# A change to a kernel

A Trainium2 kernel in raw Bass. Each change is traced through the code before it is run; then its result is given, and at the end why.

## The inputs

From the reference program:

~~~python
D_MODEL = 1024
BATCH = 1
SEQ = 512
DEPTH = 2
PLE_DIM = 256
N_EVEN = (DEPTH + 1) // 2
N_ODD = DEPTH // 2
A_WIDTH = D_MODEL // 2
A_GROUPS = 4
A_GROUP_DIM = A_WIDTH // A_GROUPS
A_CHUNK = 128
B_HEADS = 4
B_HEAD_DIM = (D_MODEL // 2) // B_HEADS
B_WIDTH = B_HEADS * B_HEAD_DIM
B_CONV = 4
B_CHUNK = 64
C_HEADS = 8
C_HEAD_DIM = D_MODEL // (2 * C_HEADS)
C_VALUE_DIM = 2 * C_HEAD_DIM
Q_BLOCK = 128
D_FF = 4 * D_MODEL
EVEN_IN = 2 * A_WIDTH + 4 * B_WIDTH + 2 * B_HEADS
NORM_EPS = 1e-6
RES_SCALE = 0.5
CHUNK = 64
CONV_DIM = D_MODEL // 2
CONV_WIDTH = 3
HG_HEADS = 4
HG_DK = 128
HG_DV = (D_MODEL // 2) // HG_HEADS
HG_FDIM = HG_HEADS * HG_DK
HG_WIDTH = HG_HEADS * HG_DV
SB_HEADS = 16
SB_HEAD_DIM = D_MODEL // SB_HEADS
SB_WIDTH = SB_HEADS * SB_HEAD_DIM
D_FF_2 = 4 * D_MODEL
N_EVEN_2 = (DEPTH + 1) // 2
N_ODD_2 = DEPTH // 2
AB_IN = 3 * CONV_DIM + 2 * HG_FDIM + 2 * HG_WIDTH
AB_MIX = CONV_DIM + HG_WIDTH
EPS = 1e-6
_drawn_inputs = setup_inputs
def setup_inputs(seed=0):
    out = dict(first_inputs(seed))
    for name, value in second_inputs(seed + 1).items():
        if name != "x":
            out[name + "_2"] = value
    return out
def setup_inputs(seed=0):
    import zlib
    import numpy as np
    out = dict(_drawn_inputs(seed))
    spreads = {}
    factors = {'gmlp_v_gain': 3.249,
     'attn_q_gain': 2.854,
     'attn_k_gain': 3.046,
     'ln_ple': 4.688,
     'norm_mix_2': 6.713,
     'norm_mlp_2': 46.01,
     'hg_norm_2': 200.0,
     'lb_logits_2': 8.0,
     'q_norm_2': 200.0,
     'k_norm_2': 200.0,
     'w_qkv_2': 8.0,
     'w_out_c_2': 8.0}
    for name, (base, spread) in spreads.items():
        noise = np.random.default_rng([zlib.crc32(name.encode()), seed]).standard_normal(out[name].shape)
        drawn = base * np.exp(spread * noise) if base else spread * noise
        out[name] = __import__('jax').numpy.asarray(drawn.astype(out[name].dtype))
    for name, factor in factors.items():
        out[name] = (out[name] * factor).astype(out[name].dtype)
    return out
~~~

## The kernel

This version passes the check below. Parts that the changes do not touch are left out, as marked.

~~~python
import math
from contextlib import ExitStack
import concourse.bass as bass
from concourse import mybir
F32 = mybir.dt.float32
F32R = mybir.dt.float32r
I32 = mybir.dt.int32
U32 = mybir.dt.uint32
ALU = mybir.AluOpType
ACT = mybir.ActivationFunctionType
AX_X = mybir.AxisListType.X
P = 128
T = 512
# ... lines 14 to 22 left out
class Steps:
    def __init__(self, sem, names, first=0):
        self.sem, self.names, self.n, self.first = sem, list(names), 0, first
        assert len(set(self.names)) == len(self.names)
    def __call__(self, name):
        assert self.names[self.n % len(self.names)] == name, (self.names[self.n % len(self.names)], name)
        self.n += 1
        return self.sem, 1
    def at(self, unit, name):
# ... lines 32 to 37 stand in the diff
    for name, count in [("ln_mix_e", ND), ("ln_mix_o", ND), ("ln_mlp", 2 * ND), ("ln_ple", 2 * ND),
                        ("gmlp_v_gain", 4), ("gdn_out_gain", 1), ("gdn_conv", 48), ("attn_sub_gain", 1),
                        ("attn_q_gain", 1), ("attn_k_gain", 1),
# ... lines 41 to 45 left out
        index[name] = at
        rows.append((name, at, count))
        at += count
    return rows, index, -(-at // P)
def program(nc: bass.Bass, dram, out, upto="end"):
    rows, col, n_tables = vector_rows()
    ctx = ExitStack()
    with ctx:
        def sb(name, shape, dt=F32):
            return ctx.enter_context(nc.sbuf_tensor(name, shape, dt))
        def sem(name):
            return ctx.enter_context(nc.semaphore(name))
        h = sb("h", [P, ND, T])
        x_hi = sb("x_hi", [P, ND, T], F32R)
        x_lo = sb("x_lo", [P, ND, T], F32R)
        m_hi = sb("m_hi", [P, ND, T], F32R)
        m_lo = sb("m_lo", [P, ND, T], F32R)
# ... lines 63 to 74 stand in the diff
        ident_r = sb("ident_r", [P, P], F32R)
        barred = sb("barred", [P, P], F32R)
        level = sb("level", [P, LEVELS, P])
        level0_low = sb("level0_low", [P, P])
        vt = sb("vt", [P, n_tables * P])
        idx = sb("idx", [P, P])
        small = sb("small", [P, 96])
        mod = sb("mod", [P, 96])
        mod_gain = sb("mod_gain", [P, 4 * ND])
        beta_nat = sb("beta_nat", [P, NT, 4])
        g_nat = sb("g_nat", [P, NT, 4])
        gc_nat = sb("gc_nat", [P, NT, 4])
# ... lines 87 to 105 left out
        class Phases:
            def __init__(self, eng, me):
                self.eng, self.me, self.n = eng, me, 0
# ... lines 109 to 153 left out
        arena_start = nc.sbuf_base
# ... lines 155 to 177 left out
        s_xor_t = take([P])
# ... lines 179 to 416 left out
        slot_mark, slot_marked = sb("slot_mark", [P, 2]), sem("slot_marked")
# ... lines 418 to 470 left out
        def cut_mlp(pool, i):
            for c in range(6):
# ... lines 473 to 479 left out
                pool.wait_ge(*std_cut(i, c, "hi"))
# ... lines 481 to 492 left out
        def dense(pe, q, j, hi, lo, rhs_ready=None, ks=range(ND), wide=False, apart=None, passed=None):
# ... lines 494 to 515 left out
        def dense_pair(pe, first, second, hi, lo, rhs_ready, wide=False, within=None, ahead=None, lag=3, within_at=5,
                       passed=None):
# ... lines 518 to 687 left out
        def ada_finish(v, layer):
# ... lines 689 to 693 left out
            nc.vector.tensor_tensor(shift_cut[:, layer, :, 1], shift, shift_cut[:, layer, :, 0].bitcast(F32), ALU.subtract
# ... lines 695 to 700 left out
        def link(ins):
            chain[0] += 1
            ins.then_inc(setup_dve, 1)
# ... lines 704 to 709 stand in the diff
            link(nc.vector.tensor_scalar(ident[:, :], idx[:, :], 0.0, None, ALU.is_equal))
            nc.vector.tensor_copy(small[:, 33:34], ones[:, 0:1]).then_inc(consts_ready, 1)
            link(nc.vector.tensor_scalar(upper[:, :], idx[:, :], 0.0, None, ALU.is_ge))
            link(nc.vector.tensor_scalar(upper_s[:, :], idx[:, :], 0.0, None, ALU.is_gt))
            link(nc.vector.tensor_copy(ident_r[:, :], ident[:, :]))
            nc.vector.tensor_copy(small[:, 33:34], ones[:, 0:1]).then_inc(consts_ready, 1)
            link(nc.vector.tensor_scalar(barred[:, :], upper[:, :], -BIG, None, ALU.mult))
            link(nc.vector.tensor_scalar(lower_s[:, :], idx[:, :], 0.0, None, ALU.is_lt))
# ... lines 718 to 726 left out
            for k in range(ND):
                v.wait_ge(first_hi, k + 1)
                nc.vector.scalar_tensor_tensor(out=x_lo[:, k, :], in0=ps[2 + k % 4][:, :], scalar=vt[:, k:k + 1],
                                               in1=x_hi[:, k, :].bitcast(F32), op0=ALU.mult, op1=ALU.subtract
                                               ).then_inc(first_lo, 1)
        def tables_vector(v):
# ... lines 733 to 741 left out
            nc.vector.tensor_tensor(gates_lo[:, :, :], gates_w[:, :, :], gates_hi[:, :, :].bitcast(F32), ALU.subtract
                                    ).then_inc(gates_split, 1)
        def level_masks(v):
# ... lines 745 to 750 stand in the diff
            for lv in range(LEVELS - 1, 0, -1):
                link(nc.vector.tensor_tensor(level[:, lv, :], level[:, lv, :], level[:, lv - 1, :], ALU.subtract))
# ... lines 753 to 756 left out
        def small_first(v):
# ... lines 758 to 760 left out
            nc.vector.tensor_copy(small[:, 34:35], ones[:, 0:1]).then_inc(for_act, 1)
# ... lines 762 to 766 left out
            nc.vector.tensor_copy(small[:, 35:36], ones[:, 0:1]).then_inc(for_act, 1)
# ... lines 768 to 780 left out
        norm_pe = Steps(sem("norm_pe"), ["sum"], first=1)
        norm_act = Steps(sem("norm_act"), [f"sq{k}" for k in range(ND)] + ["ln", "rstd"], first=1)
        norm_dve = Steps(sem("norm_dve"), [f"acc{k}" for k in range(1, ND - 2)], first=1)
        full_act = Steps(sem("full_act"), [f"hi{k}" for k in range(ND)])
        full_dve = Steps(sem("full_dve"), ["t0", "t1"] + sum(([f"lo{k}", f"t{k + 2}"] for k in range(6)), []) + ["lo6", "lo7"])
        raw_hi, raw_lo, raw_sum = sem("raw_hi"), sem("raw_lo"), sem("raw_sum")
        X, M = (x_hi, x_lo), (m_hi, m_lo)
        RAW_INTO = {1: X, 2: X, 3: M, 4: X, 5: X, 7: X, 9: X}
# ... lines 789 to 806 left out
        def shift_rows(pe, i):
            pe.wait_ge(shift_split, 2 * SHIFTED.index(i) + 2)
            for j in range(2):
                pe.wait_ge(*std_cut(SHIFTED.index(i) + 2, j))
# ... lines 811 to 816 left out
        def shift_turn(pe, i):
            pe.wait_ge(shift_kept, SHIFTED.index(i) + 1)
# ... lines 819 to 836 left out
        def raw_low(v, i, k):
            if i in RAW_INTO:
                hi, lo = RAW_INTO[i]
                v.wait_ge(raw_hi, ND * RAW.index(i) + k + 1)
# ... lines 841 to 848 left out
        def norm_add_last(v, i):
            if i in RAW_INTO:
# ... lines 851 to 856 left out
                v.wait_ge(raw_sum, 2 * RAW.index(i) + 1)
# ... lines 858 to 880 left out
        def norm_tensor(pe, i):
            if i in RAW_INTO:
                pe.wait_ge(raw_sum, 2 * RAW.index(i) + 2)
                nc.tensor.matmul(norm_bank(i)[:, :], ones[:, :], rb[:, 1, :], start=True, stop=True).then_inc(*norm_pe("sum"))
# ... lines 885 to 890 left out
            nc.tensor.matmul(norm_bank(i)[:, :], ones[:, :], sq[:, 0, :], start=False, stop=True).then_inc(*norm_pe("sum"))
            if i >= 6:
                idle_passes(14)
        def norm_root(act, i):
            act.wait_ge(*norm_pe.at(i, "sum"))
# ... lines 896 to 899 left out
        def norm_scalar(act, i):
            if i in SHIFTED:
                act.wait_ge(shift_rowed, SHIFTED.index(i) + 1)
                nc.scalar.activation(shift_row[:, :], ps[6][0:2, 0:2 * P], ACT.Copy).then_inc(shift_kept, 1)
# ... lines 904 to 910 left out
        def full(v, i, k, tiles):
            f = FULL.index(i)
            if k >= 3:
                v.wait_ge(*full_dve.at(f, f"lo{k - 3}"))
            nc.vector.scalar_tensor_tensor(out=full_tile(i, k, tiles), in0=h[:, k, :], scalar=norm_gain(i, k)[0], in1=rs[:, :],
                                           op0=ALU.mult, op1=ALU.mult).then_inc(*full_dve(f"t{k}"))
        def full_low(v, i, k, tiles):
            f = FULL.index(i)
            v.wait_ge(*full_act.at(f, f"hi{k}"))
            if i in SHIFTED:
                v.wait_ge(*raw_passed(i, k))
            nc.vector.scalar_tensor_tensor(out=x_lo[:, k, :], in0=full_tile(i, k, tiles), scalar=norm_gain(i, k)[1],
                                           in1=x_hi[:, k, :].bitcast(F32), op0=ALU.add,
                                           op1=ALU.subtract).then_inc(*full_dve(f"lo{k}"))
            if k + 2 < ND:
                full(v, i, k + 2, tiles)
        def full_high(act, i, k, tiles):
            act.wait_ge(*full_dve.at(FULL.index(i), f"t{k}"))
            if i in SHIFTED:
                act.wait_ge(*raw_passed(i, k))
            nc.scalar.activation(x_hi[:, k, :], full_tile(i, k, tiles), ACT.Identity,
                                 bias=norm_gain(i, k)[1]).then_inc(*full_act(f"hi{k}"))
        def norm_vector(v, i):
            if i in SHIFTED:
                v.wait_ge(shift_turned, SHIFTED.index(i) + 1)
# ... lines 936 to 973 left out
        def half_part(pe, name, half, n, places, mixed=None):
            q, j = quads[name] + half, n // 2
            bank = half_bank(name, half, n)
            hi, lo = M
# ... lines 978 to 1044 left out
        def mlp_tensor(pe, i, norm_before):
# ... lines 1046 to 1074 left out
            def product(hp, what, out, b_hi, b_lo, start=True, stop=True):
                n = place(hp, what)
                pe.wait_ge(*low_cut(i, hp, what))
                hi, lo = half_slot(w_hi, n), half_slot(w_lo, n)
# ... lines 1079 to 1096 left out
            def g_product(hp, c):
# ... lines 1098 to 1105 left out
                hi, lo = half_slot(w_hi, n), half_slot(w_lo, n)
# ... lines 1107 to 1171 left out
        def mlp_scalar(act, i, norm_before, next_norm):
            def std_mid(n):
                act.wait_ge(*std_at(i, f"free{n}"))
                if n >= 2:
                    act.wait_ge(*std_at(i, f"lo{n - 2}"))
                nc.scalar.activation(tt[:, n % 2, :], sq[:, n % 2, :], ACT.Square).then_inc(std_act, 1)
                act.wait_ge(*std_acted(i, "sq", n))
                nc.scalar.activation(m_hi[:, n, :], tt[:, n % 2, :], ACT.Copy).then_inc(std_act, 1)
            def t_high(p):
                act.wait_ge(*t_at(i, f"sum{8 * (p // 2) + 6 + p % 2}"))
                nc.scalar.activation(xt_hi[:, p, :], t_pair(p), ACT.Copy).then_inc(t_act, 1)
            def g_high(hp, c):
# ... lines 1184 to 1187 left out
                nc.scalar.activation(half_slot(w_hi, n), g_half(hp, c), ACT.Copy).then_inc(ml_hi, 1)
            def high(hp, what):
# ... lines 1190 to 1195 left out
                nc.scalar.activation(half_slot(w_hi, n), pair_block(hp, what), ACT.Copy).then_inc(ml_hi, 1)
            def snap(hp, what, dst):
# ... lines 1198 to 1200 left out
                nc.scalar.activation(dst, first_sum[:, FIRST], ACT.Copy).then_inc(ml_snap, 1)
            def pair_mid(hp, which):
# ... lines 1203 to 1208 left out
                act.wait_ge(*(pair_out(i, hp - 1, f"lo{which}") if hp > 1 else std_at(i, "lo5")))
                nc.scalar.activation(tt[:, which, :], sq[:, which, :], ACT.Square).then_inc(ml_act, 1)
                act.wait_ge(*pair_act(i, hp, f"sq{which}"))
                nc.scalar.activation(m_hi[:, mid_tile(hp) + which, :], tt[:, which, :], ACT.Copy).then_inc(ml_act, 1)
# ... lines 1213 to 1292 left out
        def mlp_vector(v, i, layer2, norm_before, next_norm):
            def std_out(n):
# ... lines 1295 to 1301 left out
                elif n < 2:
                    nc.vector.tensor_tensor(relu, bank[:, :], rs[:, :], ALU.mult).then_inc(first_scaled, 1)
                    v.wait_ge(first_scaled, 2 * SHIFTED.index(norm_before) + n + 1)
# ... lines 1305 to 1308 left out
            def std_rest(n):
                v.wait_ge(*std_acted(i, "hi", n))
                nc.vector.tensor_tensor(m_lo[:, n, :], tt[:, n % 2, :], m_hi[:, n, :].bitcast(F32), ALU.subtract
                                        ).then_inc(std_dve, 1)
            def t_sums(two):
# ... lines 1314 to 1317 left out
                for p in pairs:
# ... lines 1319 to 1321 left out
                    nc.vector.tensor_tensor(t[:, T1], t[:, T1], t[:, T3], ALU.subtract).then_inc(t_dve, 1)
                for p in pairs:
                    t = t_pair(p)
                    v.wait_ge(*t_at(i, f"sum{at + p % 2}"))
                    nc.vector.scalar_tensor_tensor(out=t[:, T2], in0=t[:, T2], scalar=shift(2 * p + 1), in1=t[:, T1],
                                                   op0=ALU.add, op1=ALU.subtract).then_inc(t_dve, 1)
                for p in pairs:
                    t = t_pair(p)
                    v.wait_ge(*t_at(i, f"sum{at + 2 + p % 2}"))
                    nc.vector.scalar_tensor_tensor(out=t[:, T4], in0=t[:, T4], scalar=shift(2 * p + 1), in1=t[:, T2],
                                                   op0=ALU.add, op1=ALU.subtract).then_inc(t_dve, 1)
                for p in pairs:
                    t = t_pair(p)
                    nc.vector.scalar_tensor_tensor(out=t[:, T3], in0=t[:, T2], scalar=shift(2 * p), in1=t[:, T3],
                                                   op0=ALU.subtract, op1=ALU.subtract).then_inc(t_dve, 1)
            def t_low(p):
                v.wait_ge(*t_acted(i, "hi", p))
# ... lines 1339 to 1589 left out
        def gmlp_tensor(pe):
            dense_pair(pe, *gmlp_chunks(0), x_hi, x_lo, normed(0), ahead=lambda k: y_turn(pe, k + 4) if k < 4 else None)
            for g in range(4):
# ... lines 1593 to 1603 left out
                nc.tensor.matmul(ps[2][:, :], ones[:, :], gm_v, start=True, stop=True).then_inc(*gmlp_pe("mean"))
# ... lines 1605 to 1608 left out
                nc.tensor.matmul(ps[3][:, :], ones[:, :], sq[:, 0, :], start=True, stop=True).then_inc(*gmlp_pe("var"))
# ... lines 1610 to 1625 left out
                pe.wait_ge(*gmlp_act.at(g, "nat"))
# ... lines 1627 to 1641 left out
        def gmlp_scalar(act):
# ... lines 1643 to 1652 left out
            def high(g):
                act.wait_ge(*gmlp_dve.at(g, "us"))
                nc.scalar.activation(m_hi[:, g, :], tt[:, 0, :], ACT.Copy).then_inc(gm_hi, 1)
            front(0)
            for g in range(4):
# ... lines 1658 to 1672 left out
                nc.scalar.activation(gm_nat.rearrange("p b t -> p (b t)"), ps[4][:, :], ACT.Copy).then_inc(*gmlp_act("nat"))
# ... lines 1674 to 1765 left out
        def gates_raw(act):
            act.wait_ge(*gates_pe.at(0, "logits"))
            nc.scalar.activation(ga_raw[0:8, :], ps[6][0:8, :], ACT.Copy).then_inc(*gates_act("raw"))
# ... lines 1769 to 1824 left out
        delta_out_act = Steps(sem("delta_out_act"), ["o_raw", "o_sq", "o_ln", "o_rs", "o_hi"])
# ... lines 1826 to 1833 left out
        def delta_rows(pe, u):
            pe.wait_ge(*dfront_dve.at(u, "gtri"))
            if u >= 2:
                pe.wait_ge(*delta_out_act.at(u - 2, "o_ln"))
# ... lines 1838 to 1842 left out
        def delta_k_sum(pe, u):
# ... lines 1844 to 1846 left out
            nc.tensor.matmul(ps[6][:, :], ones[:, :], sq[:, 1, :], start=True, stop=True).then_inc(*dfront_pe("k_sum"))
        def delta_q_sum(pe, u):
# ... lines 1849 to 1851 left out
            nc.tensor.matmul(ps[7][:, :], ones[:, :], sq[:, 0, :], start=True, stop=True).then_inc(*dfront_pe("q_sum"))
        def delta_summed(pe, u):
            pe.wait_ge(*delta_out_act.at(u, "o_sq"))
            nc.tensor.matmul(ps[3][:, :], ones[:, :], dl_w, start=True, stop=True).then_inc(delta_o_sum, 1)
# ... lines 1856 to 1967 left out
        def delta_z_raw(act, u):
            act.wait_ge(*done(quads["delta"] + u, 3))
            nc.scalar.activation(dl_z, ps[1][:, :], ACT.Copy).then_inc(bank_free[3], 1)
        def delta_scalar(act):
# ... lines 1972 to 1974 left out
            def o_high(u):
                act.wait_ge(*delta_out_dve.at(u, "o_g"))
                nc.scalar.activation(m_hi[:, 4 + u, :], tt[:, 0, :], ACT.Copy).then_inc(*delta_out_act("o_hi"))
            for u in range(4):
# ... lines 1979 to 1983 left out
                def taken(dst, bank, step, n=T):
                    act.wait_ge(*delta_pe.at(u, {"y": "turn"}.get(step[0], step[0]) + step[1:]))
                    nc.scalar.activation(dst, ps[bank][:, 0:n], ACT.Copy).then_inc(*delta_act(step))
# ... lines 1987 to 2026 left out
                nc.scalar.activation(dl_o, ps[2][:, :], ACT.Copy).then_inc(*delta_out_act("o_raw"))
                act.wait_ge(*delta_out_act.at(u, "o_raw"))
                nc.scalar.activation(dl_w, dl_o, ACT.Square).then_inc(*delta_out_act("o_sq"))
# ... lines 2030 to 2067 left out
        def delta_decays(v, u):
# ... lines 2069 to 2073 left out
            nc.vector.tensor_tensor(kdcol, blocks(ps[2][:, :])[:, :, P - 1:P].rearrange("p b o -> p (b o)"), gccol,
                                    ALU.subtract).then_inc(*dfront_dve("kd_arg"))
# ... lines 2076 to 2084 left out
        def delta_k_normal(v, u):
            v.wait_ge(*dfront_act.at(u, "k_rs"))
            nc.vector.tensor_tensor(dl_k, dl_k, rb[:, 1, :], ALU.mult).then_inc(*dfront_dve("k_n"))
        def delta_q_normal(v, u):
            v.wait_ge(*dfront_act.at(u, "q_rs"))
            nc.vector.scalar_tensor_tensor(out=dl_q, in0=dl_q, scalar=float(P) ** -0.5, in1=rb[:, 0, :],
                                           op0=ALU.mult, op1=ALU.mult).then_inc(*dfront_dve("q_n"))
        def delta_vector(v):
            def gated(u):
                v.wait_ge(*delta_out_act.at(u, "o_rs"))
# ... lines 2095 to 2099 left out
            def rest(u):
                v.wait_ge(*delta_out_act.at(u, "o_hi"))
                nc.vector.tensor_tensor(m_lo[:, 4 + u, :], tt[:, 0, :], m_hi[:, 4 + u, :].bitcast(F32),
                                        ALU.subtract).then_inc(*delta_out_dve("o_lo"))
            for u in range(4):
# ... lines 2105 to 2116 left out
                nc.vector.tensor_tensor(dl_at, ps[4][:, :], dl_dtb, ALU.mult).then_inc(*delta_dve("at"))
# ... lines 2118 to 2171 left out
                for b in range(3):
# ... lines 2173 to 2183 left out
                    nc.vector.tensor_tensor(dl_vn[:, s], dl_u[:, s], ps[4][:, s], ALU.subtract
# ... lines 2185 to 2192 left out
        OUT_BESIDE = {(6, 2): ([(0, range(0, 2))], [(0, range(2, 4))]), (6, 3): ([(1, range(0, 2))], [(1, range(2, 4))]),
                      (7, 0): ([(2, range(4))], [(3, range(4))]), (7, 1): ([(4, range(0, 2))], [(4, range(2, 4))]),
                      (7, 2): ([(5, range(0, 2))], [(5, range(2, 4))]), (7, 3): ([(6, range(4))], [(7, range(4))])}
# ... lines 2196 to 2207 stand in the diff
                return quads[self.quad] + n // 4, n % 4
            def from_raw(self, x, w):
                return self.raw and x != "v" and w < 2
            def part(self, pe, x, w, ks):
                if w >= 8:
                    return
                n = QKV_ORDER.index((x, w))
                q, j = self.chunk(x, w)
                hi, lo = M if self.from_raw(x, w) else X
# ... lines 2217 to 2219 left out
                for k in ks:
                    if self.raw and (x, w) == ("v", 0):
                        pe.wait_ge(*full_dve.at(FULL.index(3), f"lo{k}"))
# ... lines 2223 to 2236 left out
                            (("q", u + 2, range(6, 8)), ("k", u + 2, range(0, 3))),
                            (("k", u + 2, range(3, 6)), ("k", u + 2, range(6, 8))))[i][half]
                self.part(pe, x, w, ks)
# ... lines 2240 to 2260 stand in the diff
                    pe.wait_ge(*self.k_rooted.at(w + 1, "k_ln"))
                else:
# ... lines 2263 to 2269 left out
            def taken(self, act, x, w, buf):
# ... lines 2271 to 2273 left out
                nc.scalar.activation(buf, bank[:, :], ACT.Copy).then_inc(bank_free[j % 4], 1)
# ... lines 2275 to 2280 left out
            def squared(self, act, x, w):
                if w >= 8:
                    return
                buf, root, c = (self.q[w % 2], self.q_rooted, 0) if x == "q" else (self.k[w % 2], self.k_rooted, 1)
                if not self.from_raw(x, w):
# ... lines 2286 to 2291 stand in the diff
                act.wait_ge(self.q_summed, w + 1)
                rsqrt(act, self.q_rooted, w, "q", bank[:, :], rb[:, 0, :], tt[:, 1, :], 1.0 / 64)
            def k_root(self, act, w, bank):
                if w >= 8:
                    return
                act.wait_ge(self.k_summed, w + 1)
                rsqrt(act, self.k_rooted, w, "k", bank[:, :], rb[:, 1, :], tt[:, 2, :], 1.0 / 64)
            def v_natural(self, act, w):
                act.wait_ge(self.v_turned, w + 1)
                nc.scalar.activation(self.nat, self.v_bank(w)[:, :], ACT.Copy).then_inc(self.v_nat, 1)
            def q_normal(self, v, w, gain):
                v.wait_ge(*self.q_rooted.at(w, "q_rs"))
                nc.vector.scalar_tensor_tensor(out=self.q[w % 2], in0=self.q[w % 2], scalar=gain, in1=rb[:, 0, :],
                                               op0=ALU.mult, op1=ALU.mult).then_inc(self.q_n, 1)
            def k_normal(self, v, w, gain):
                v.wait_ge(*self.k_rooted.at(w, "k_rs"))
# ... lines 2308 to 2318 left out
        at_q, at_k = [take([T]) for _ in range(2)], [take([T]) for _ in range(2)]
        at_v, at_nat = take([T]), take([T])
        at_pr = [take([2, T]) for _ in range(3)]
# ... lines 2322 to 2332 stand in the diff
            return at_small[:, c:c + 2]
        def at_bank(u):
            return ps[1] if u < 7 else ps[7]
        def attn_constants():
# ... lines 2337 to 2339 left out
            link(last)
            link(nc.vector.tensor_scalar(at_o, at_bias, 0.0, BIG, ALU.is_lt, ALU.mult))
# ... lines 2342 to 2349 stand in the diff
                if g >= N_ITEMS:
                    return
# ... lines 2352 to 2357 left out
                for r in range(2):
                    half = slice(64 * r, 64 * r + 64)
                    last = nc.tensor.matmul(pair[g % 3][:, r, 0:n], at_q[u % 2][half, b * P:(b + 1) * P],
                                            at_k[u % 2][half, 0:n], start=True, stop=True)
                last.then_inc(at_z, 1)
            def values(u):
                pe.wait_ge(at_kept, NT * u + NT)
                pe.wait_ge(f.v_nat, u + 1)
                if u + 2 < 8:
                    pe.wait_ge(*f.q_rooted.at(u + 2, "q_ln"))
# ... lines 2368 to 2380 left out
            for g in range(N_ITEMS):
# ... lines 2382 to 2392 left out
                if (u, i) == (7, 1):
                    pe.wait_ge(*half_added("out_o", 0, 3))
# ... lines 2395 to 2403 left out
        def attn_scalar(act):
            f = at_front
            def exps(g):
# ... lines 2407 to 2410 left out
                for r in range(2):
                    nc.scalar.activation(at_pr[g % 3][:, r, 0:n], at_pr[g % 3][:, r, 0:n], ACT.Exp,
                                         bias=at_col(g, "max")[:, r:r + 1], accum_out=at_col(g, "sum")[:, r:r + 1]
                                         ).then_inc(at_exp, 1)
            def raw(u):
                act.wait_ge(at_pv, u + 1)
# ... lines 2417 to 2422 stand in the diff
            def o_high(u):
                act.wait_ge(at_o_t, u + 1)
                nc.scalar.activation(m_hi[:, u, :], tt[:, 0, :], ACT.Copy).then_inc(at_o_hi, 1)
# ... lines 2426 to 2442 left out
            for g in range(N_ITEMS):
                u, i, b, n = item(g)
                if i == 0 and u:
                    raw(u - 1)
                if i == 1:
# ... lines 2448 to 2460 stand in the diff
                    o_root(6, ps[1])
                if i == 0:
                    if 0 < u < 7:
                        o_root(u - 1, ps[1])
                    if u < 7:
                        f.taken(act, "v", u, at_v)
                if (u, i) == (6, 1):
# ... lines 2468 to 2473 stand in the diff
        def attn_vector(v):
            f = at_front
            k_gain = vt[:, col["attn_k_gain"]:col["attn_k_gain"] + 1]
            def maxima(g):
# ... lines 2478 to 2484 left out
                nc.vector.scalar_tensor_tensor(out=sloped, in0=at_dist[:, T - n:T].unsqueeze(1).to_broadcast([P, 2, n]),
                                               scalar=0.5 ** (u + 1), in1=pair[g % 3][:, :, 0:n], op0=ALU.mult,
# ... lines 2487 to 2492 stand in the diff
                                               op1=ALU.mult).then_inc(at_o_t, 1)
            def rest(u):
                v.wait_ge(at_o_hi, u + 1)
                nc.vector.tensor_tensor(m_lo[:, u, :], tt[:, 0, :], m_hi[:, u, :].bitcast(F32), ALU.subtract
# ... lines 2497 to 2516 left out
            for g in range(N_ITEMS):
# ... lines 2518 to 2520 left out
                nc.vector.reciprocal(at_col(g, "inv"), at_col(g, "sum")).then_inc(*at_share("inv"))
# ... lines 2522 to 2524 left out
                v.wait_ge(*at_share.at(g, "p0"))
                nc.vector.scalar_tensor_tensor(out=p0, in0=p1, scalar=at_col(g, "lam")[:, 1:2], in1=p0, op0=ALU.mult,
# ... lines 2527 to 2533 stand in the diff
                    turned_o(u - 1)
                if i == 1 and u < 7:
# ... lines 2536 to 2541 stand in the diff
            rest(7)
        arena_at[0] = 0
        st_q, st_k = [take([T]) for _ in range(2)], [take([T]) for _ in range(2)]
        st_v, st_nat = take([T]), take([T])
# ... lines 2546 to 2552 stand in the diff
        st_seen = at_dist
        st_item = Steps(sem("st_item"), ["sp", "sum", "open", "lw"])
# ... lines 2555 to 2557 left out
        def stick_tensor(pe):
            f = st_front
# ... lines 2560 to 2573 left out
            def values(u):
                pe.wait_ge(st_kept, NT * u + NT)
                pe.wait_ge(f.v_nat, u + 1)
                if u + 2 < 8:
                    pe.wait_ge(*f.q_rooted.at(u + 2, "q_ln"))
# ... lines 2579 to 2615 left out
        def stick_scalar(act):
# ... lines 2617 to 2636 left out
            def mixed(u):
                act.wait_ge(st_pv, u + 1)
                nc.scalar.activation(m_hi[:, u, :], pv_bank(u)[:, :], ACT.Copy).then_inc(st_hi, 1)
# ... lines 2640 to 2648 left out
            for g in range(N_ITEMS):
# ... lines 2650 to 2654 left out
                    mixed(u - 1)
                if i == 1:
                    f.k_root(act, u + 1, ps[1])
# ... lines 2658 to 2663 stand in the diff
                    f.q_root(act, u + 2, ps[1])
                soft(g + 2, g if i in (1, 3) else None)
                if (u, i) == (7, 1):
                    f.v_natural(act, 7)
                if i == 0:
                    kept(g)
                if i == 0 and u < 7:
                    f.taken(act, "v", u, st_v)
                if (u, i) == (6, 1):
# ... lines 2673 to 2678 stand in the diff
            k_gain = vt[:, col["k_norm_2"]:col["k_norm_2"] + 1]
            def rest(u):
                v.wait_ge(st_hi, u + 1)
                nc.vector.tensor_tensor(m_lo[:, u, :], pv_bank(u)[:, :], m_hi[:, u, :].bitcast(F32), ALU.subtract
# ... lines 2683 to 2687 left out
            for g in range(N_ITEMS):
# ... lines 2689 to 2699 left out
                last.then_inc(*st_item("sum"))
                for n_out in out_ends(*divmod(g - 1, NT), 1):
                    add_half(v, "out_c", 0, n_out, gate_col(1, 0, n_out))
                if i == 1 and 0 < u < 7:
# ... lines 2704 to 2711 stand in the diff
                nc.vector.tensor_tensor(buf[:, :, n - P:n], buf[:, :, n - P:n],
                                        barred[:, :].bitcast(F32).unsqueeze(1).to_broadcast([P, 2, P]), ALU.add
                                        ).then_inc(*st_item("lw"))
                if (u, i) == (7, 0):
                    rest(6)
                for n_out in out_ends(u, i, 0):
                    add_half(v, "out_c", 0, n_out, gate_col(1, 0, n_out))
            add_half(v, "out_c", 0, 7, gate_col(1, 0, 7))
# ... lines 2720 to 2726 left out
        conv_act = Steps(sem("conv_act"), ["hi"])
        conv_dve = Steps(sem("conv_dve"), ["y0", "y1", "y2", "t", "lo"])
# ... lines 2729 to 2736 left out
        hout_act = Steps(sem("hout_act"), ["o_raw", "o_sq", "o_ln", "o_rs", "o_hi"])
# ... lines 2738 to 2753 left out
        def hgrn_summed(pe, u):
            pe.wait_ge(*hout_act.at(u, "o_sq"))
            nc.tensor.matmul(ps[6][:, :], ones[:, :], sq[:, 0, :], start=True, stop=True).then_inc(hout_sum, 1)
        def hgrn_tensor(pe):
# ... lines 2758 to 2796 left out
            for u in range(4):
                def beside(l):
                    first, n = HGRN_BESIDE[l]
                    for d in range(first, first + n, 2):
                        if u < 3:
                            x = "fgqv"[d // 8]
                            if x == "q" and u:
                                pe.wait_ge(*hout_act.at(u - 1, "o_ln"))
# ... lines 2805 to 2835 left out
                if u:
                    pe.wait_ge(*hout_act.at(u - 1, "o_raw"))
# ... lines 2838 to 2846 left out
        def hgrn_scalar(act):
            def conv(n):
                if n:
                    act.wait_ge(*conv_dve.at(n - 1, "t"))
                for c, buf in enumerate((cv_b, cv_c)):
                    q, j = conv_chunk(n, c)
                    act.wait_ge(*done(q, j))
                    nc.scalar.activation(buf, ps[j % 2][:, :], ACT.Copy).then_inc(bank_free[j], 1)
            def conv_high(n):
                act.wait_ge(*conv_dve.at(n, "t"))
                nc.scalar.activation(m_hi[:, n, :], tt[:, 0, :], ACT.Copy).then_inc(*conv_act("hi"))
# ... lines 2858 to 2870 left out
            def plain(u, x, buf):
                q, j = hgrn_chunk(u, x)
                act.wait_ge(*done(q, j))
                nc.scalar.activation(buf, hgrn_bank(u, x)[:, :], ACT.Copy).then_inc(bank_free[j], 1)
# ... lines 2875 to 2884 left out
            def o_high(u):
                act.wait_ge(*hout_dve.at(u, "o_g"))
                nc.scalar.activation(m_hi[:, 4 + u, :], tt[:, 0, :], ACT.Copy).then_inc(*hout_act("o_hi"))
# ... lines 2888 to 2897 left out
            for u in range(4):
# ... lines 2899 to 2907 left out
                nc.scalar.activation(hg_vn, ps[7][:, :], ACT.Copy).then_inc(*hgrn_act("vn"))
                decay(u, 4)
                act.wait_ge(*hgrn_pe.at(u, "k_turn"))
                nc.scalar.activation(hg_kn, ps[5][:, :], ACT.Copy).then_inc(*hgrn_act("kn"))
# ... lines 2912 to 2923 left out
                nc.scalar.activation(hg_o, ps[2][:, :], ACT.Copy).then_inc(*hout_act("o_raw"))
                act.wait_ge(*hout_act.at(u, "o_raw"))
                nc.scalar.activation(sq[:, 0, :], hg_o, ACT.Square).then_inc(*hout_act("o_sq"))
            o_root(3)
            o_high(3)
        def hgrn_vector(v):
            link(nc.vector.memset(hg_reset, 1.0))
            link(nc.vector.memset(blocks(hg_reset)[:, :, 0:1], 0.0))
            def conv(n):
# ... lines 2933 to 2947 left out
                v.wait_ge(*conv_act.at(n, "hi"))
                nc.vector.tensor_tensor(m_lo[:, n, :], tt[:, 0, :], m_hi[:, n, :].bitcast(F32), ALU.subtract
                                        ).then_inc(*conv_dve("lo"))
# ... lines 2951 to 2998 left out
            def gated(u):
                v.wait_ge(*hout_act.at(u, "o_rs"))
# ... lines 3001 to 3239 left out
~~~

## The check

Each version is built for the chip and then run in the instruction-level simulator with its race detector on. The run must end, and the outputs must be finite and agree with the reference within bounds. A version can fail by a data race, a semaphore race, a deadlock, NaN or inf, wrong values, a read of memory that it has not written, or a refusal by the build. The simulator fills memory that was never written with NaN and refuses most reads of bytes that still belong to an earlier tile.

## Change 1, to the kernel above

~~~diff
--- before.py
+++ after.py
@@ -32,6 +32,16 @@
         return self.sem, (unit - self.first) * len(self.names) + self.names.index(name) + 1
     def before(self, unit):
         return self.sem, unit * len(self.names)
+class Chain:
+    def __init__(self, sem, names, short_names, short):
+        self.sem, self.names, self.short_names, self.short = sem, list(names), list(short_names), set(short)
+    def __call__(self, name):
+        assert name in self.names
+        return self.sem, 1
+    def at(self, unit, name):
+        def names(u):
+            return self.short_names if u in self.short else self.names
+        return self.sem, sum(len(names(u)) for u in range(unit)) + names(unit).index(name) + 1
 def vector_rows():
     rows, at = [], 0
     index = {}
@@ -63,12 +73,18 @@
         w_raw = sb("w_raw", [P, 4, ND, P])
         w_hi = sb("w_hi", [P, 4, ND, P], F32R)
         w_lo = sb("w_lo", [P, 4, ND, P], F32R)
+        sq_start = nc.sbuf_base
         sq = sb("sq", [P, 2, T])
+        sq_rest = nc.alloc_sbuf_tensor_at("sq_rest", [P, 2, T], F32R, offset=sq_start)
         rb = sb("rb", [P, 2, T])
         tt = sb("tt", [P, 3, T])
         ident = sb("ident", [P, P])
+        ones_start = nc.sbuf_base
         ones = sb("ones", [P, P])
+        ones_r = nc.alloc_sbuf_tensor_at("ones_r", [P, P], F32R, offset=ones_start)
+        ones64_start = nc.sbuf_base
         ones64 = sb("ones64", [P, P])
+        ones64_r = nc.alloc_sbuf_tensor_at("ones64_r", [P, P], F32R, offset=ones64_start)
         upper = sb("upper", [P, P])
         upper_s = sb("upper_s", [P, P])
         lower_s = sb("lower_s", [P, P])
@@ -704,6 +720,7 @@
             nc.vector.wait_ge(setup_dve, chain[0])
         def setup_vector(v):
             link(nc.vector.memset(ones[:, :], 1.0))
+            link(nc.vector.tensor_copy(ones_r[:, :], ones[:, :]))
             link(nc.vector.memset(small[:, :], 0.0))
             link(nc.vector.memset(eps_col, EPS))
             v.wait_ge(iota_done, 3)
@@ -745,6 +762,7 @@
             link(nc.vector.tensor_tensor(t_idx, s_idx, t_idx, ALU.bitwise_xor))
             link(nc.vector.tensor_copy(s_xor_t, t_idx))
             link(nc.vector.tensor_scalar(ones64[:, :], s_xor_t, 64.0, None, ALU.is_lt))
+            link(nc.vector.tensor_copy(ones64_r[:, :], ones64[:, :]))
             for lv in range(LEVELS):
                 link(nc.vector.tensor_scalar(level[:, lv, :], s_xor_t, float(2 ** (lv + 1)), None, ALU.is_lt))
         def level_rings(v):
@@ -2196,12 +2214,13 @@
         def out_ends(u, i, place):
             return [n for n, ks in OUT_BESIDE.get((u, i), ([], []))[place] if ks[-1] == 3]
         class Front:
-            def __init__(self, name, out, q, k, v, nat):
+            def __init__(self, name, out, q, k, v, nat, sq_hi):
+                self.sq_hi = sq_hi
                 self.out, self.raw = out, name == "attn"
                 self.quad, self.q, self.k, self.v, self.nat = name, q, k, v, nat
                 self.q_summed, self.k_summed, self.v_turned = (sem(f"{name}_{x}") for x in ("q_sum", "k_sum", "v_turn"))
-                self.q_rooted = Steps(sem(f"{name}_q_root"), ["sq", "q_ln", "q_rs"])
-                self.k_rooted = Steps(sem(f"{name}_k_root"), ["sq", "k_ln", "k_rs"])
+                self.q_rooted = Chain(sem(f"{name}_q_root"), ["sq", "hi", "lo", "q_ln", "q_rs"], ["sq", "q_ln", "q_rs"], range(2))
+                self.k_rooted = Chain(sem(f"{name}_k_root"), ["sq", "hi", "lo", "k_ln", "k_rs"], ["sq", "k_ln", "k_rs"], range(2))
                 self.v_nat, self.q_n, self.k_n = (sem(f"{name}_{x}") for x in ("v_nat", "q_n", "k_n"))
             def chunk(self, x, w):
                 n = QKV_ORDER.index((x, w))
@@ -2240,21 +2259,29 @@
             def q_sum(self, pe, w, bank):
                 if w >= 8:
                     return
-                pe.wait_ge(*self.q_rooted.at(w, "sq"))
+                pe.wait_ge(*self.q_rooted.at(w, "sq" if w < 2 else "lo"))
                 if w == 1:
                     pe.wait_ge(*freed(*self.chunk("k", 0)))
                 if w > 1:
                     pe.wait_ge(self.v_nat, w - 1)
-                nc.tensor.matmul(bank[:, :], ones64[:, :], sq[:, 0, :], start=True, stop=True).then_inc(self.q_summed, 1)
+                if w < 2:
+                    nc.tensor.matmul(bank[:, :], ones64[:, :], sq[:, 0, :], start=True, stop=True).then_inc(self.q_summed, 1)
+                    return
+                nc.tensor.matmul(bank[:, :], ones64_r[:, :], self.sq_hi[0], start=True, stop=False)
+                nc.tensor.matmul(bank[:, :], ones64_r[:, :], sq_rest[:, 0, :], start=False, stop=True).then_inc(self.q_summed, 1)
             def k_sum(self, pe, w, bank, bank_read=None):
                 if w >= 8:
                     return
-                pe.wait_ge(*self.k_rooted.at(w, "sq"))
+                pe.wait_ge(*self.k_rooted.at(w, "sq" if w < 2 else "lo"))
                 if w == 1:
                     pe.wait_ge(*self.q_rooted.at(1, "q_ln"))
                 if w > 1:
                     pe.wait_ge(*bank_read)
-                nc.tensor.matmul(bank[:, :], ones64[:, :], sq[:, 1, :], start=True, stop=True).then_inc(self.k_summed, 1)
+                if w < 2:
+                    nc.tensor.matmul(bank[:, :], ones64[:, :], sq[:, 1, :], start=True, stop=True).then_inc(self.k_summed, 1)
+                    return
+                nc.tensor.matmul(bank[:, :], ones64_r[:, :], self.sq_hi[1], start=True, stop=False)
+                nc.tensor.matmul(bank[:, :], ones64_r[:, :], sq_rest[:, 1, :], start=False, stop=True).then_inc(self.k_summed, 1)
             def v_turn(self, pe, w, bank_read):
                 pe.wait_ge(*freed(*self.chunk("v", w)))
                 if w < 7:
@@ -2286,6 +2313,19 @@
                     self.taken(act, x, w, buf)
                 act.wait_ge(*freed(*self.chunk(x, w)))
                 nc.scalar.activation(sq[:, c, :], buf, ACT.Square).then_inc(*root("sq"))
+            def square_high(self, act, x, w):
+                if w < 2 or w >= 8:
+                    return
+                root, c = (self.q_rooted, 0) if x == "q" else (self.k_rooted, 1)
+                act.wait_ge(*root.at(w, "sq"))
+                nc.scalar.activation(self.sq_hi[c], sq[:, c, :], ACT.Copy).then_inc(*root("hi"))
+            def square_rest(self, v, x, w):
+                if w < 2 or w >= 8:
+                    return
+                root, c = (self.q_rooted, 0) if x == "q" else (self.k_rooted, 1)
+                v.wait_ge(*root.at(w, "hi"))
+                nc.vector.tensor_tensor(sq_rest[:, c, :], sq[:, c, :], self.sq_hi[c].bitcast(F32), ALU.subtract
+                                        ).then_inc(*root("lo"))
             def q_root(self, act, w, bank):
                 if w >= 8:
                     return
@@ -2322,11 +2362,13 @@
         at_w = take([NT, T])
         at_bias, at_o, at_sq, at_rb, at_ln = take([T]), take([T]), take([T]), take([T]), take([T])
         at_small = take([4 * 8])
-        at_front = Front("attn", "out_o", at_q, at_k, at_v, at_nat)
+        at_sq_hi = nc.alloc_sbuf_tensor_at("at_sq_hi", [P, 2, T], F32R, offset=arena_start + 4 * 22 * T)
+        at_sq_rest = nc.alloc_sbuf_tensor_at("at_sq_rest", [P, T], F32R, offset=arena_start + 4 * 18 * T)
+        at_front = Front("attn", "out_o", at_q, at_k, at_v, at_nat, [at_sq_hi[:, c, :] for c in range(2)])
         at_z, at_turn, at_pv, at_o_summed = sem("at_z"), sem("at_turn"), sem("at_pv"), sem("at_o_sum")
         at_max, at_exp, at_kept, at_sloped = sem("at_max"), sem("at_exp"), sem("at_kept"), sem("at_sloped")
         at_share = Steps(sem("at_share"), ["inv", "lam", "p0", "diff"])
-        at_mix = Steps(sem("at_mix"), ["o_raw", "o_sq", "o_ln", "o_rs"])
+        at_mix = Chain(sem("at_mix"), ["o_raw", "o_sq", "hi", "lo", "o_ln", "o_rs"], ["o_raw", "o_sq", "o_ln", "o_rs"], [7])
         at_o_t, at_o_hi, at_o_lo = sem("at_o_t"), sem("at_o_hi"), sem("at_o_lo")
         def at_col(g, what):
             c = 8 * (g % 4) + 2 * ("max", "sum", "inv", "lam").index(what)
@@ -2342,8 +2384,13 @@
             link(nc.vector.tensor_tensor(at_bias, at_bias, at_o, ALU.add))
             link(nc.vector.tensor_scalar(at_dist, at_bias, -1.0, None, ALU.mult))
         def attn_summed(pe, u, bank):
-            pe.wait_ge(*at_mix.at(u, "o_sq"))
-            nc.tensor.matmul(bank[:, :], ones[:, :], at_sq, start=True, stop=True).then_inc(at_o_summed, 1)
+            if u == 7:
+                pe.wait_ge(*at_mix.at(u, "o_sq"))
+                nc.tensor.matmul(bank[:, :], ones[:, :], at_sq, start=True, stop=True).then_inc(at_o_summed, 1)
+                return
+            pe.wait_ge(*at_mix.at(u, "lo"))
+            nc.tensor.matmul(bank[:, :], ones_r[:, :], m_hi[:, 7, :], start=True, stop=False)
+            nc.tensor.matmul(bank[:, :], ones_r[:, :], at_sq_rest[:, :], start=False, stop=True).then_inc(at_o_summed, 1)
         def attn_tensor(pe):
             f = at_front
             def scores(g):
@@ -2417,6 +2464,9 @@
                 nc.scalar.activation(at_o, at_bank(u)[:, :], ACT.Copy).then_inc(*at_mix("o_raw"))
                 act.wait_ge(*at_mix.at(u, "o_raw"))
                 nc.scalar.activation(at_sq, at_o, ACT.Square).then_inc(*at_mix("o_sq"))
+                if u < 7:
+                    act.wait_ge(*at_mix.at(u, "o_sq"))
+                    nc.scalar.activation(m_hi[:, 7, :], at_sq, ACT.Copy).then_inc(*at_mix("hi"))
             def o_root(u, bank):
                 act.wait_ge(at_o_summed, u + 1)
                 rsqrt(act, at_mix, u, "o", bank[:, :], at_rb, at_ln, 1.0 / P)
@@ -2448,13 +2498,15 @@
                     f.k_root(act, u + 1, ps[1])
                 if i == 2:
                     f.squared(act, "q", u + 2)
-                    f.v_natural(act, u)
                 if i == 3:
                     f.q_root(act, u + 2, ps[1])
                 exps(g + 1)
                 act.wait_ge(at_turn, g + 1)
                 nc.scalar.activation(at_w[:, 0:b + 1, b * P:(b + 1) * P],
                                      pair[g % 3][:, 0, 0:n].rearrange("p (k t) -> p k t", t=P), ACT.Copy).then_inc(at_kept, 1)
+                if i == 2:
+                    f.square_high(act, "q", u + 2)
+                    f.v_natural(act, u)
                 if i == (2 if u == 7 else 1) and u:
                     o_high(u - 1)
                 if (u, i) == (7, 1):
@@ -2468,6 +2520,7 @@
                     f.taken(act, "v", 7, sq[:, 0, :])
                 if i == 3:
                     f.squared(act, "k", u + 2)
+                    f.square_high(act, "k", u + 2)
             raw(7)
             o_root(7, ps[6])
             o_high(7)
@@ -2487,6 +2540,10 @@
                                                op1=ALU.add).then_inc(at_sloped, 1)
                 v.wait_ge(at_sloped, g + 1)
                 nc.vector.tensor_reduce(at_col(g, "max"), sloped, AX_X, ALU.max, negate=True).then_inc(at_max, 1)
+            def o_square_rest(u):
+                v.wait_ge(*at_mix.at(u, "hi"))
+                nc.vector.tensor_tensor(at_sq_rest[:, :], at_sq, m_hi[:, 7, :].bitcast(F32), ALU.subtract
+                                        ).then_inc(*at_mix("lo"))
             def turned_o(u):
                 v.wait_ge(*at_mix.at(u, "o_rs"))
                 nc.vector.scalar_tensor_tensor(out=tt[:, 0, :], in0=at_o, scalar=sub_gain, in1=at_rb, op0=ALU.mult,
@@ -2527,7 +2584,11 @@
                                                op1=ALU.add).then_inc(*at_share("diff"))
                 for n_out in out_ends(u, i, 0):
                     add_half(v, "out_o", 0, n_out, 1.0)
+                if i == 0:
+                    f.square_rest(v, "k", u + 1)
                 maxima(g + 2)
+                if i == 0 and u:
+                    o_square_rest(u - 1)
                 if i == 0 and u < 7:
                     f.q_normal(v, u + 1, q_gain_o)
                 if i == (2 if u == 7 else 1) and u:
@@ -2536,6 +2597,8 @@
                     f.k_normal(v, u + 1, k_gain)
                 if i == (3 if u == 7 else 2) and u:
                     rest(u - 1)
+                if i == 2:
+                    f.square_rest(v, "q", u + 2)
                 for n_out in out_ends(u, i, 1):
                     add_half(v, "out_o", 0, n_out, 1.0)
             turned_o(7)
@@ -2546,7 +2609,7 @@
         st_log = [take([2, T]) for _ in range(3)]
         st_sp, st_sum = take([2, T]), take([2, T])
         st_w = take([2 * NT, T]).rearrange("p (r k) t -> p r k t", r=2)
-        st_front = Front("stick", "out_c", st_q, st_k, st_v, st_nat)
+        st_front = Front("stick", "out_c", st_q, st_k, st_v, st_nat, [m_hi[:, 7, :], m_lo[:, 7, :]])
         st_z, st_turn, st_pv = sem("st_z"), sem("st_turn"), sem("st_pv")
         st_soft = Steps(sem("st_soft"), ["abs", "exp", "ln"])
         st_weight, st_kept, st_hi = sem("st_weight"), sem("st_kept"), sem("st_hi")
@@ -2658,6 +2721,7 @@
                 if i == 2:
                     f.squared(act, "q", u + 2)
                     kept(g)
+                    f.square_high(act, "q", u + 2)
                     if u < 7:
                         f.v_natural(act, u)
                 if i == 3:
@@ -2673,6 +2737,7 @@
                     f.taken(act, "v", 7, sq[:, 0, :])
                 if i == 3:
                     f.squared(act, "k", u + 2)
+                    f.square_high(act, "k", u + 2)
             mixed(7)
         def stick_vector(v):
             f = st_front
@@ -2704,8 +2769,12 @@
                     rest(u - 1)
                 if i == 1 and u < 7:
                     f.q_normal(v, u + 1, q_gain_s)
+                if i == 1:
+                    f.square_rest(v, "k", u + 1)
                 if i == 2 and u < 7:
                     f.k_normal(v, u + 1, k_gain)
+                if i == 3:
+                    f.square_rest(v, "q", u + 2)
                 v.wait_ge(*st_item.at(g, "sum"))
                 nc.vector.tensor_tensor(buf, z, total, ALU.subtract).then_inc(*st_item("open"))
                 v.wait_ge(*st_item.at(g, "open"))
~~~

### Trace

1. Hunks in order.
- `Chain`: a step counter with a shorter name list for some units.
- Aliases: `sq_rest` over `sq`, `ones_r` over `ones`, `ones64_r` over `ones64`, all F32R.
- Setup: linked self-copies fill `ones_r` and `ones64_r`.
- `Front`: takes `sq_hi`; `q_rooted` and `k_rooted` become Chains, short for w 0 and 1.
- `q_sum` and `k_sum`: two F32R matmuls for w >= 2.
- `square_high` (ScalarE) and `square_rest` (VectorE) are new.
- Attention: `at_sq_hi` at 22T, `at_sq_rest` at 18T; `at_mix` is a Chain, short for unit 7; `attn_summed` is split for u < 7, with its high part in `m_hi[:, 7, :]`.
- `attn_scalar`: `v_natural` moves behind the kept copy. `attn_vector`: new rest calls.
- Stick: high parts in `m_hi[:, 7, :]` and `m_lo[:, 7, :]`; new calls on both engines.

2. Chain counts. For q_rooted, units 0 and 1 emit 3 each, so unit 2 starts at 6: sq 7, hi 8, lo 9, q_ln 10, q_rs 11. Unit 7 ends at 6 + 6*5 = 36. `square_high` and `square_rest` return for w < 2 and w >= 8, which matches `range(2)`. For `at_mix`, units 0 to 6 give 42, then unit 7 has o_raw 43, o_sq 44, o_ln 45, o_rs 46. `if u < 7` guards "hi", and `o_square_rest(u - 1)` reaches at most 6. Counts agree. `Chain` has no `before`; no printed line calls it on these objects.

3. Is any increment unordered, now that two engines raise one semaphore? ScalarE raises sq, waits for it, and raises hi. VectorE waits for hi and raises lo. TensorE waits for lo and raises q_summed, on which ScalarE waits before q_ln. The next unit's sq comes later on ScalarE: q_root(u+2) is at (u,3), and squared q u+3 is at (u+1,2). For k, root(u+1) is at (u,1) and squared u+2 is at (u,3). `at_mix` follows the same chain. Every value has one producer.

4. Addresses. Lines 2319 to 2322 take q and k 4T, v and nat 2T, pr 6T, w 4T: 16T. Then at_bias is 16T, at_o 17T, at_sq 18T, at_rb 19T, at_ln 20T, and at_small starts at 21T with 32 floats. So 18T is exactly at_sq, and 22T to 24T lies past at_small, if the arena counter was zero at at_q; the reset is in lines left out. The stick takes 4+2+6+4+8 = 24T, so the arena already spans 24T. Could `at_dist` lie there? `st_seen = at_dist` keeps it apart from st_w, which covers 16T to 24T. `sloped` is not printed, but exps reads `at_pr[g % 3]` in place, so it most likely is at_pr.

5. In-place writes. `square_rest` has output and first input at identical addresses. The hazard that the Trainium skill's VectorE page describes is partial overlap under 2x_2P; tensor_tensor never enters that mode, and the overlap here is exact. All operands are SBUF over full partitions, so the start quadrants match.

6. F32R operands: who writes them? `ones_r` and `ones64_r` are written by tensor_copy under the F32R name, each linked, which means incremented and waited. `ones` is copied before the first `consts_ready`. The `sq_rest` and `at_sq_rest` slices are written under those names, and `sq_hi` by ScalarE Copy into F32R. Reads through `bitcast(F32)` are byte views. Stationary 128x128 and moving 512 columns fit one bank, with start True then False. The fp32 readers of `ones` still see 1.0.

7. Is `m_hi[:, 7, :]` live in attention? `from_raw` projections for w 0 and 1 read M. The first write is in raw(0) at (1,0). Before it, ScalarE at (0,1) passed k_root(1), whose sum needs k chunk 1 evacuated; q 1 is rooted before its own later use. Output matmuls beside (6,2) to (7,3) name ks inside 0 to 3 with half 0. The last temporary write is raw(6) at (7,0); its matmul is waited for through at_o_summed before o_high(7) writes the final value.

8. Stick. q's high part goes to m_hi 7 at (0,2) to (5,2), k's to m_lo 7 at (0,3) to (5,3). Rewriting m_hi 7 at (1,2) follows q_root(2) at (0,3), which waited q_summed. m_lo 7 is rewritten at (1,3) after k_root(2) at (1,1). mixed(7) comes after the loop. The front has raw False, so its projections read X. No overlap.

9. Reuse of `sq`. Squared q u+3 overwrites `sq_rest` 0 after q_root(u+2) waited for both matmuls. `taken(act, "v", 7, sq[:, 0, :])` at (6,1) comes after w=7's root at (5,3). For `at_sq`, raw(u) follows o_root(u-1), which waited at_o_summed. at_o is untouched, so `turned_o` reads valid data.

10. Deadlock, stick q. At (u,3) VectorE takes `square_rest(q, u+2)` before "open". hi comes at (u,2) after kept(g), which needs that item's turn. Could q_sum stand before that turn on TensorE? It already waits `v_nat, w - 1` = u+1, raised by `v_natural(u)` after kept(g) in the passing order, so q_sum stands behind the turn. ScalarE's q_root at (u,3) needs lo; VectorE reaches it with soft(u,3), issued at (u,1). No cycle there. For k, hi is at (u-1,3), lo at (u,1), root at (u,1); q_normal needs only q_root from (u-1,3). It closes unless k_sum stands before values(u-1), whose place is not printed.

11. Deadlock, attention k. hi at (u-1,3), lo at (u,0) ahead of `maxima(g + 2)`, root at (u,1). VectorE's diff at (u,0) needs exps(u,0), which ScalarE issued at (u-1,3) before squared k. That closes.

12. Attention q. lo stands at the end of (u,2), after maxima of (u+1,0), so scores of that item must precede q_sum on TensorE. `v_natural(u)` now stands behind `act.wait_ge(at_turn, g + 1)`, so q_sum, which waits v_nat u+1, must follow the turn of (u,2). ScalarE needs q_sum only at (u,3). The TensorE order is in lines 2382 to 2403, left out. The stick's same front tolerates exactly that order, but that does not prove this one.

13. Attention o. raw(u-1) gives hi at (u,0); lo follows maxima(g+2). ScalarE's o_root(u-1) comes after kept(g), for which the turn needs only diff(g), ahead of both. A summed matmul placed before scores(g+2) would cycle; unseen. For u=7, o_root(6) is later than item 0. At (7,2) a TensorE wait on v_nat 8 before the turn would also cycle; none is printed.

14. Precision. High and rest F32R terms with exact ones carry nearly full fp32 sums, so the roots should barely move.

15. Weighing. No printed line gives a race, bad count, bad address or illegal operand. What remains is a possible deadlock from TensorE order in attention at q_sum and attn_summed. The riskiest new access is the high part in `m_hi[:, 7, :]`, closed by o_root's `act.wait_ge(at_o_summed, u + 1)` before the next write. The forecast is a pass.

Verdict before the run: it passes the check (chance of passing: 77 in 100).

### Result

The version read memory that it had not written, or went out of bounds.

~~~text
RuntimeError: Attempt to read data for sbuf tensor ones (id: 19) accessed memory that's potentially conflicting with
  - ones_r_50 (line 84, 
~~~

## Trying a fix

The message, cut after "(line 84, ", refuses a read of `ones`, id 19. Its line 84 is the allocation of `ones_r` in the failing version. `setup_vector` memsets `ones`, then the change's `tensor_copy(ones_r[:, :], ones[:, :])` writes the same bytes under another tensor. Later fp32 reads, such as `small[:, 33:34]` from `ones[:, 0:1]`, still name `ones`; which read stopped is not shown. `ones64` with `ones64_r` repeats it for w < 2. A repair needs one tensor per constant, filled as F32R and viewed as F32 by the old readers. Doing this at the allocation covers left-out readers and takes no space. `ident` can hold the source ones until its own later write. `sq_rest` and `at_sq_rest` differ: their printed readers follow the newest name.

~~~diff
--- before.py
+++ after.py
@@ -80,10 +80,8 @@
         tt = sb("tt", [P, 3, T])
         ident = sb("ident", [P, P])
-        ones_start = nc.sbuf_base
-        ones = sb("ones", [P, P])
-        ones_r = nc.alloc_sbuf_tensor_at("ones_r", [P, P], F32R, offset=ones_start)
-        ones64_start = nc.sbuf_base
-        ones64 = sb("ones64", [P, P])
-        ones64_r = nc.alloc_sbuf_tensor_at("ones64_r", [P, P], F32R, offset=ones64_start)
+        ones_r = sb("ones_r", [P, P], F32R)
+        ones = ones_r[:, :].bitcast(F32)
+        ones64_r = sb("ones64_r", [P, P], F32R)
+        ones64 = ones64_r[:, :].bitcast(F32)
         upper = sb("upper", [P, P])
         upper_s = sb("upper_s", [P, P])
@@ -720,6 +718,6 @@
             nc.vector.wait_ge(setup_dve, chain[0])
         def setup_vector(v):
-            link(nc.vector.memset(ones[:, :], 1.0))
-            link(nc.vector.tensor_copy(ones_r[:, :], ones[:, :]))
+            link(nc.vector.memset(ident[:, :], 1.0))
+            link(nc.vector.tensor_copy(ones_r[:, :], ident[:, :]))
             link(nc.vector.memset(small[:, :], 0.0))
             link(nc.vector.memset(eps_col, EPS))
@@ -762,6 +760,5 @@
             link(nc.vector.tensor_tensor(t_idx, s_idx, t_idx, ALU.bitwise_xor))
             link(nc.vector.tensor_copy(s_xor_t, t_idx))
-            link(nc.vector.tensor_scalar(ones64[:, :], s_xor_t, 64.0, None, ALU.is_lt))
-            link(nc.vector.tensor_copy(ones64_r[:, :], ones64[:, :]))
+            link(nc.vector.tensor_scalar(ones64_r[:, :], s_xor_t, 64.0, None, ALU.is_lt))
             for lv in range(LEVELS):
                 link(nc.vector.tensor_scalar(level[:, lv, :], s_xor_t, float(2 ** (lv + 1)), None, ALU.is_lt))
~~~

Both names of each constant now reach one tensor, so no second owner can take the bytes, and every printed writer produces F32R. The space total is unchanged, and the chain counts its links itself. The views must accept the existing slices, as other bitcast patterns likely do. The larger risk is hidden behind setup: the `sq_rest` and `at_sq_rest` aliases may be refused, or the TensorE order in attention may deadlock. That keeps the chance moderate. Chance of passing: 66 in 100.

The patched version passed the check.

The run confirms that one allocation per constant, with an F32 view, passes, and that the `sq_rest` and `at_sq_rest` aliases and the TensorE order pass too; the patched version was not run on a chip. Apart from the short use of `ident` as a source, the operands and their bytes are as before, so the patch only quiets the check. The try's "A repair needs one tensor per constant" is too strong: by the rule below, giving `ones_r` and `ones64_r` bytes of their own would also end the overlap, if there is room; no run tried that. It adds no order and gives up no part of the change. The need for the `ident` hunk is unproven.

## Why change 1 failed

The rule is inferred from the stated check, the message and the pass with `sq_rest` still in place: once an overlapping tensor has written bytes, most reads under the other name are refused until that name writes them again. Before the change, `ones` and `ones64` each had their range alone.

For this pair a chip would likely be unharmed (not run): the copy overlaps itself exactly, is linked, and both names hold 1.0 in the same bytes. Only the checker objects.

The trace in hindsight. Step 6 went wrong. It accepted `ones_r` because tensor_copy writes it under its F32R name, then closed with "The fp32 readers of `ones` still see 1.0". That holds for byte values but assumes that the checker follows values instead of owners. The trace asked who writes the new name and not who owns the old name's bytes afterwards. It missed the `ones64` pair in the same way.

The printed order showed it: memset under `ones`, copy under `ones_r`, then `ones[:, 0:1]` read in setup with no write under `ones` between.

Step 9 checked reuse of `sq` only by waits. The likely reason that it survives the ownership rule is the fresh ScalarE write under `sq`, by `squared` or, for v 7, by `taken`, which was not said. Step 15 repeated the error of step 6: its "No printed line gives a race, bad count, bad address or illegal operand" passed over the read of `ones` after the write of `ones_r`, and it named `m_hi[:, 7, :]` as the riskiest new access instead.

Steps 10, 12, 13 and 15 put the remaining risk in a TensorE-order deadlock. The patched version keeps those Chains, waits and call positions and ends, so that cycle does not occur in the simulator.

To carry over. When a change lays a second separately allocated tensor over an existing one, list every read under either name, and check that the last write of its bytes before it was under the name that it reads. A `bitcast` view of one allocation, as in the patched version, does not raise the conflict.
